# A change to a kernel

A Trainium2 kernel in raw Bass for eight cores. Each change is traced through the code before it is run; then its result is given, and at the end why.

## The inputs

From the reference program:

~~~python
D_MODEL = 1024
BATCH = 16
SEQ = 256
DEPTH = 2
DEC_BATCH = 8
DEC_SEQ = 1024
PAST_LEN = 512
GRID_W = 64
N_EVEN = (DEPTH + 1) // 2
N_ODD = DEPTH // 2
D_MIX = D_MODEL
D_FF = 4 * D_MODEL
EPS = 1e-6
GLA_HEADS = 4
GLA_DK_HEAD = (D_MODEL // 2) // GLA_HEADS
GLA_DV_HEAD = (3 * D_MODEL // 4) // GLA_HEADS
GLA_DK = GLA_HEADS * GLA_DK_HEAD
GLA_DV = GLA_HEADS * GLA_DV_HEAD
GLA_LOWRANK = 16
GLA_TAU = 16.0
GLA_CHUNK = 64
FNET_WIDTH = D_MIX - GLA_DV
FNET_GROUPS = 4
FNET_GROUP_DIM = FNET_WIDTH // FNET_GROUPS
EV_SIZES = (GLA_DK, GLA_DK, GLA_DV, GLA_DV, GLA_LOWRANK, GLA_LOWRANK, FNET_WIDTH)
EV_IN = sum(EV_SIZES)
GMLP_WIDTH = D_MIX // 2
GMLP_GROUPS = 4
GMLP_GROUP_DIM = GMLP_WIDTH // GMLP_GROUPS
GMLP_CHUNK = 128
CONV_WIDTH = D_MIX - GMLP_WIDTH
CONV_K = 3
OD_SIZES = (2 * GMLP_WIDTH, CONV_WIDTH, CONV_WIDTH, CONV_WIDTH)
OD_IN = sum(OD_SIZES)
N_MOD = 6
kernel_name = "hybrid_diffusion_gla_fnet_gmlp_shortconv_step"
def setup_inputs(seed: int = 0) -> dict:
    key = jax.random.key(seed)
    ks = iter(jax.random.split(key, 40))
    nrm = lambda shape, s: jax.random.normal(next(ks), shape, jnp.float32) * s
    D = D_MODEL
    st_shape = (DEC_BATCH, N_EVEN, GLA_HEADS, GLA_DK_HEAD, GLA_DV_HEAD)
    return {
        "x_prompt": nrm((BATCH, SEQ, D), 1.0),
        "x_sample": nrm((DEC_BATCH, DEC_SEQ, D), 1.0),
        "state_gla_fwd": nrm(st_shape, 0.5),
        "state_gla_bwd": nrm(st_shape, 0.5),
        "c": nrm((DEC_BATCH, D), 1.0),
        "c_ctx": nrm((D,), 1.0),
        "ada_w": nrm((DEPTH, D, N_MOD * D), 0.5 * D ** -0.5),
        "ada_b": nrm((DEPTH, N_MOD * D), 0.02),
        "norm_mix_g": 1.0 + nrm((DEPTH, D), 0.02),
        "norm_ffn_g": 1.0 + nrm((DEPTH, D), 0.02),
        "ffn_w1": nrm((DEPTH, D, D_FF), D ** -0.5),
        "ffn_w2": nrm((DEPTH, D_FF, D), D_FF ** -0.5),
        "ev_w_in": nrm((N_EVEN, D, EV_IN), D ** -0.5),
        "ev_w_out": nrm((N_EVEN, D_MIX, D), D_MIX ** -0.5),
        "gla_w2_f": nrm((N_EVEN, GLA_LOWRANK, GLA_DK), GLA_LOWRANK ** -0.5),
        "gla_b2_f": nrm((N_EVEN, GLA_DK), 0.5),
        "gla_w2_b": nrm((N_EVEN, GLA_LOWRANK, GLA_DK), GLA_LOWRANK ** -0.5),
        "gla_b2_b": nrm((N_EVEN, GLA_DK), 0.5),
        "gla_norm_g": 1.0 + nrm((N_EVEN, GLA_DV_HEAD), 0.02),
        "od_w_in": nrm((N_ODD, D, OD_IN), D ** -0.5),
        "od_w_out": nrm((N_ODD, D_MIX, D), D_MIX ** -0.5),
        "gmlp_ws": nrm((N_ODD, GMLP_GROUPS, GMLP_CHUNK, GMLP_CHUNK), GMLP_CHUNK ** -0.5),
        "gmlp_b": 1.0 + nrm((N_ODD, GMLP_GROUPS, GMLP_CHUNK), 0.02),
        "conv_w": nrm((N_ODD, CONV_K, CONV_WIDTH), CONV_K ** -0.5),
        "final_norm_g": 1.0 + nrm((D,), 0.02),
    }
~~~

## The kernel

This version passes the check below. Parts that the changes do not touch are left out, as marked.

~~~python
import contextlib
import numpy as np
import concourse.bass as bass
import concourse.mybir as mybir
from concourse.bass_utils import run_bass_kernel_spmd
F32 = mybir.dt.float32
BF16 = mybir.dt.bfloat16
AF = mybir.ActivationFunctionType
ALU = mybir.AluOpType
NCORES = 8
D = 1024
NSLOT = 3
T_ALL = 1536
NMB = 3
EPS = 1e-6
MO = (2, 0, 1)
XP = (2, 0, 1)
def _consts():
# ... lines 19 to 23 left out
    s = np.arange(128)[:, None]
    t = np.arange(128)[None, :]
    cb = np.zeros((128, CB_W2), np.float32)
    cb[:, CB_ID:CB_ID + 128] = np.eye(128)
    cb[:, CB_TRI:CB_TRI + 128] = (s <= t) / 16.0
    cb[:, CB_TRI + 128:CB_TRI + 256] = (s >= t) / 16.0
    cb[:, CB_MASK:CB_MASK + 128] = (s <= t)
    cb[:, CB_MASK + 128:CB_MASK + 256] = (s >= t)
# ... lines 32 to 39 stand in the diff
        sc = 1.0 / np.sqrt(64.0 * L)
        return (np.cos(ang) * sc).astype(np.float32), (-np.sin(ang) * sc).astype(np.float32)
    p = np.arange(128)
    d = np.zeros((128, 2, 8, 512), np.float32)
    for par in range(2):
        for jj in range(4):
            cc, ss = trig(2 * (128 * jj + p) + par, np.arange(512), 1024)
# ... lines 47 to 50 left out
    for jj in range(2):
# ... lines 52 to 56 left out
CB_ID, CB_TRI, CB_MASK, CB_CS, CB_W2, CB_WST, CB_N = 0, 128, 384, 640, 896, 1920, 2432
# ... lines 58 to 64 left out
        self.at = {k: (i + 1) * step for i, k in enumerate(order or [])}
    def done(self, key):
        self.count += self.step
        if self.fixed:
            assert self.at[key] == self.count, (key, self.at[key], self.count)
        else:
            assert key not in self.at, key
            self.at[key] = self.count
        return self.sem, self.step
class Queue:
    def __init__(self, engine):
        self.engine = engine
        self.passed = {}
        self.due = None
    def wait_ge(self, event, key):
        value = event.at[key]
        if self.passed.get(event, 0) >= value:
            return
        if self.due:
            self.engine.wait_ge(*self.due)
        self.passed[event] = value
        self.due = (event.sem, value)
# ... lines 87 to 95 left out
def build():
# ... lines 97 to 125 left out
    with contextlib.ExitStack() as es:
        def sb(name, shape, dt=F32):
            return es.enter_context(nc.sbuf_tensor("sb_" + name, list(shape), dt))
        def event(name, order=None, step=1):
            return Event(nc, es, name, order, step)
# ... lines 131 to 133 left out
        A = sb("A", [128, 24576], BF16)
        B = sb("B", [128, 8256], BF16)
        hT = sb("hT", [128, 8, T_ALL], BF16)
        slots = [sb("slot%d" % i, [128, 8192], BF16) for i in range(NSLOT)]
        cb = sb("cb", [128, CB_N], BF16)
# ... lines 139 to 153 left out
        rsum = sb("rsum", [128, 7 * 16])
        psf = [es.enter_context(nc.psum_tensor("psf%d" % i, [128, 512], F32)) for i in range(8)]
        xall = X[:].bitcast(F32).rearrange("p (m c t) -> p m c t", m=NMB, c=8)
# ... lines 157 to 163 stand in the diff
            return cb[0:64, CB_W2 + d * 512 + h * 128:CB_W2 + d * 512 + (h + 1) * 128]
        def wsT(g):
            return cb[:, CB_WST + g * 128:CB_WST + (g + 1) * 128]
        def msl(m):
            return slice(m * 512, (m + 1) * 512)
        def tsl(j):
            return slice(j * 128, (j + 1) * 128)
# ... lines 171 to 184 left out
        aa, n_a = carve(A, [("sg", 9216), ("xcs", 6144), ("qe1", 3072), ("ke1", 3072), ("lr", 1536), ("eb1", 1024),
                            ("junk", 192), ("ssq", 96), ("lns", 96), ("rs", 96)])
        assert n_a <= 24576, n_a
        ba, n_b = carve(B, [("sp1", 4608), ("S", 6 * 384), ("eb2", 1024), ("ats1", 256)])
        assert n_b <= 8256, n_b
# ... lines 190 to 197 stand in the diff
        v_ = [xa["v%d" % i].rearrange("p (j n) -> p j n", j=12) for i in range(2)]
        qe = [t.rearrange("p (s b t) -> p s b t", s=6, b=2) for t in (xa["qe0"], aa["qe1"])]
        ke = [t.rearrange("p (s b t) -> p s b t", s=6, b=2) for t in (xa["ke0"], aa["ke1"])]
        spv = [t.rearrange("p (d j n) -> p d j n", d=2, j=12) for t in (xa["sp0"], ba["sp1"])]
        ktk = [xa["kt0"], xa["kt1"]]
        eb = [t.bitcast(F32) for t in (xa["eb0"], aa["eb1"], ba["eb2"])]
# ... lines 204 to 252 left out
        for k, (stage, first, each) in enumerate((
                (0, 12, 1), (0, 20, 1), (1, 8, 1), (1, 16, 1), (2, 0, 2), (2, 4, 2), (2, 8, 2), (3, 0, 2), (3, 4, 2),
                (3, 8, 2), (4, 0, 1), (4, 8, 1), (4, 16, 1), (5, 0, 1))):
            for n in range(8):
                g = first + n // each
                at = (stage, g) if stage in (2, 3, 6, 7) or g < 24 else (stage + 1, g - 24)
                SUMS_AT.setdefault(at, []).append((k, n))
        SUMS = [(k, n) for k in HALVES for n in range(8)]
# ... lines 261 to 311 left out
        LASTB = MO[2]
# ... lines 313 to 343 left out
        d_pp, d_cb, d_cbw, d_wst, d_gbs = (landing("d_" + nm, [nm]) for nm in ("pp", "cb", "cbw", "wst", "gbs"))
# ... lines 345 to 353 left out
        d_ck = [landing("d_ck%d" % c, ["ada", "rows"]) for c in range(8)]
# ... lines 355 to 357 left out
        a_sc, a_table = event("a_sc", [0]), event("a_table", [0])
        a_sq = event("a_sq", SQ0 + SQ1)
        NORMS = [(n, m, 0) for n in range(5) for m in MO] + [(4, LASTB, 1)]
# ... lines 361 to 368 stand in the diff
        a_v = event("a_v", [u[1:] for u in FILL if u[0] == "v"])
        a_ea, a_la, a_eb, a_enb = (event(nm, GS) for nm in ("a_ea", "a_la", "a_eb", "a_enb"))
        a_ss = event("a_ss", [(u, jj) for u in P2 for jj in range(2)])
        a_l2, a_rs = event("a_l2", P2), event("a_rs", P2)
        TR = [u[1] for it in range(NG + 5) for u in EARLY[it] + LATER[it] if u[0] == "tr"] + [6, 7]
        a_tr = event("a_tr", TR)
        a_gs, a_gl = event("a_gs", [u[1:] for u in DFT[:4]]), event("a_gl", range(2))
        PRE = [("lr", MO[1]), ("fin", MO[1], 0), ("fin", MO[1], 1)] + [("sg", 4 * MO[1] + k) for k in range(4)]
        partial = {u: slots[0][:, i * 1024:(i + 1) * 1024].bitcast(F32) for i, u in enumerate(PRE)}
        a_pre, v_sa = event("a_pre", PRE), event("v_sa", [u[1] for u in PRE if u[0] == "sg"])
        MORE = PRE[0:3]
        v_more = event("v_more", MORE)
        W1G = [(l, hf, b, m, oc) for l in range(2) for hf in range(2) for b in range(2) for m in MO for oc in range(8)]
        a_relu = event("a_relu", W1G)
# ... lines 383 to 389 stand in the diff
        v_pm, v_pg = event("v_pm", range(8)), event("v_pg", range(8))
# ... lines 391 to 400 stand in the diff
                              if not (SORD[G % 6] == 3 and n == 1)])
        v_msk, v_att = event("v_msk", P2), event("v_att", P2)
        v_og = event("v_og", [(u, jj) for u in P2 for jj in range(2)])
        v_gl = event("v_gl", [(c2, i) for c2 in range(2) for i in range(2)])
# ... lines 405 to 422 left out
        FIN = [(m, c, 0) for m in MO[:2] for c in range(8)] + [(LASTB, c, part) for part in range(2) for c in (range(1, 8, 2), (3, 7))[part]]
        v_y = event("v_y", FIN)
        a_xg = event("a_xg", [(c, part) for part in range(2) for c in range(8)])
        p_sp = event("p_sp", [(G, n, blk) for G in GS for n in range(2) for blk in range(2)
                              if not (n == 0 and SORD[G % 6] >= 4)])
# ... lines 428 to 435 stand in the diff
        psum = {}
        slot_end = {}
        class Banks:
# ... lines 439 to 441 left out
            def take(self, key, event_, done_key):
                bank = self.banks[self.n % len(self.banks)]
                self.n += 1
                if bank in emptied:
                    PE.wait_ge(*emptied[bank])
                emptied[bank] = (event_, done_key)
                psum[key] = psf[bank]
                return psum[key]
        emptied = {}
        main, aux = Banks(range(6)), Banks((6, 7))
# ... lines 452 to 466 left out
        def tensor_program():
            mm = nc.tensor.matmul
            def stat0(m, c):
# ... lines 470 to 473 left out
                PE(mm(psum["st", 0, m][:], onesb[:], B[:, i * 512:(i + 1) * 512], start=c == 0, stop=c == 7)).then_inc(*t_st.done((0, m, c)))
            def stat(n, m, part=0):
# ... lines 476 to 483 left out
                i.then_inc(*t_st.done((n, m, part)))
            def ada(l, b):
# ... lines 486 to 494 left out
                i.then_inc(*t_ada.done((l, b)))
# ... lines 496 to 506 left out
            def idle_matmuls(ps, n):
                PE.wait_ge(d_cb, "cb")
                for _ in range(n):
                    PE(mm(ps[:], onesb[:], cb[:, 0:512], start=True, stop=True))
            PE.wait_ge(v_set, 4)
            PE.wait_ge(a_row, 0)
            for i in range(4):
                ps = main.take(("cb", i), a_cb, i)
                PE(mm(ps[:], onesb[0:1, :], srow[:, i * 512:(i + 1) * 512], start=True, stop=True)).then_inc(*t_cb.done(i))
            for c in range(8):
                stat0(2, c)
# ... lines 518 to 532 stand in the diff
                for kc in range(4):
                    PE.wait_ge(*h_done(0, MO[1], kc))
                    i = project(u, ps, kc, kc == 0, kc == 3)
                i.then_inc(*t_pre.done(u))
            def next_three(u):
                ps = aux.take(("more", u), v_more, u)
# ... lines 539 to 544 left out
            for kc in range(8):
                for u in PRE_AHEAD.get(kc, ()):
                    first_half(u)
# ... lines 548 to 554 stand in the diff
                for b in range(2):
                    for k in range(8):
# ... lines 557 to 563 stand in the diff
                PE.wait_ge(v_h, (0, 2, kc))
                for u in FIRST:
                    i = project(u, psum[u], kc, kc == 0, kc == 7)
                    if kc == 7 and u[0] == "lr":
                        i.then_inc(*t_lr.done(2))
                    elif kc == 7 and u[0] == "fin":
                        i.then_inc(*t_fin.done(u[1:]))
                    elif kc == 7:
                        i.then_inc(*t_sg.done(("a", u[1])))
# ... lines 573 to 577 left out
            def by_chunks():
                for u in CHUNKWISE:
                    (main if u in CHUNKWISE[:2] else aux).take(u, *FREED[u[0]](u))
                for kc in range(8):
                    PE.wait_ge(*h_done(0, LASTB, kc))
                    for u in CHUNKWISE:
                        i = project(u, psum[u], kc, kc == 0, kc == 7)
                        if kc == 7 and u[0] == "lr":
                            i.then_inc(*t_lr.done(LASTB))
                        elif kc == 7 and u[0] == "fin":
                            i.then_inc(*t_fin.done(u[1:]))
                        elif kc == 7:
                            i.then_inc(*t_sg.done(("a", u[1])))
            for m, unit in UNITS:
# ... lines 592 to 598 stand in the diff
                    if unit == 1:
                        by_chunks()
                    continue
                if unit == 1 and m != 2:
                    ps = main.take(("lr", m), v_lr, m)
                    for kc in half:
                        PE.wait_ge(*h_done(0, m, kc))
                        i_ = project(("lr", m), ps, kc, kc == half[0], kc == 7)
# ... lines 607 to 613 stand in the diff
                    i_.then_inc(*t_fin.done((m, c2)))
                elif 4 <= unit < 8 and 4 * m + unit - 4 not in (8, 9, 10):
                    j = 4 * m + unit - 4
                    ps = main.take(("sg", j), a_sg, ("a", j))
                    for kc in half:
# ... lines 619 to 637 stand in the diff
                    PE.wait_ge(d_gb, 1)
                    for jj in range(2):
                        for kc in range(8):
                            PE.wait_ge(*h_done(0, m, kc))
                            i_ = PE(mm(ps[:, jj * 256:(jj + 1) * 256], hT[:, kc, tsl(2 * g + jj)], wGb[kc],
                                       start=kc == 0, stop=kc == 7))
                    i_.then_inc(*t_sg.done(("b", g)))
# ... lines 645 to 677 left out
            def fill(u):
                kind = u[0]
                if kind == "q":
                    _, h, m = u
                    ps = quick.take(u, a_q, (h, m))
                    channels(ps[:], head_weight(h), 0, 128, 0, m).then_inc(*t_q.done((h, m)))
                elif kind == "k":
                    _, h, m = u
                    ps = quick.take(u, v_k, (h, m))
                    channels(ps[:], head_weight(h), 128, 128, 0, m).then_inc(*t_k.done((h, m)))
                elif kind == "v":
# ... lines 689 to 693 left out
                    i.then_inc(*t_v.done((h, g)))
                    if h == 1 and g == 2:
                        slot_end["evH01"] = (t_v, (h, g))
                elif kind == "gs":
# ... lines 698 to 707 stand in the diff
                elif kind == "gl":
                    _, c2, par = u
# ... lines 710 to 719 stand in the diff
                elif kind == "out":
                    out_projection(0, u[1], u[2], quick)
                else:
                    out_transposes(u[1])
            def out_transposes(j):
                ps = quick.take(("tr", j), a_tr, j)
# ... lines 726 to 730 left out
            def gate_logits(G):
# ... lines 732 to 738 left out
                i.then_inc(*t_a.done(G))
            def decay_sums(G):
# ... lines 741 to 747 left out
                i.then_inc(*t_b.done(G))
            def key_transposes(G):
# ... lines 750 to 757 left out
                i.then_inc(*t_tr.done(G))
            def state_products(G):
# ... lines 760 to 764 left out
                for n in range(halves):
                    for blk, (d, g) in enumerate(blocks(s)):
                        jj = n if d == 0 else 1 - n
                        PE.wait_ge(a_v, (h, g))
                        PE(mm(pss[blk][:, n * 192:(n + 1) * 192], kt[:, blk, jj, :], v_[h % 2][:, 2 * g + jj, :],
                              start=True, stop=True)).then_inc(*t_u.done((G, n, blk)))
            def scores(h, g):
# ... lines 772 to 779 left out
                i.then_inc(*t_sc.done((h, g)))
            def outputs(h, g):
                par = h % 2
                at = ats[P2.index((h, g)) % 2]
# ... lines 784 to 797 left out
                i.then_inc(*t_o.done((h, g)))
# ... lines 799 to 899 left out
        def gpsimd_program():
            dma = nc.gpsimd.dma_start
            def load(name):
                slot, n, src = W[name]
                at = in_slot[slot].index(name)
# ... lines 905 to 907 left out
            def load_half(k):
# ... lines 909 to 912 left out
                at = k % 2 * 4096
# ... lines 914 to 925 left out
            def added(n, m, c, part):
# ... lines 927 to 937 left out
                if key == last_add(n, m, part):
                    out = sum_tile(n, m)
                    at = NORMS.index((n, m, 0))
# ... lines 941 to 955 left out
            def carried_states(G):
                h, s = head_of(G)
                par = h % 2
# ... lines 959 to 1106 left out
        def scalar_program():
# ... lines 1108 to 1326 left out
            ACT.wait_ge(t_o, (3, 3))
# ... lines 1328 to 1336 left out
            for mi, m in enumerate(MO):
                for oc in range(8):
# ... lines 1339 to 1345 left out
                    if oc < 4:
                        ACT.wait_ge(t_gbc, (m, oc))
                        ACT(nc.scalar.copy(out=gbT[:, oc, msl(m)], in_=psum["gbc", m, oc][:])).then_inc(*a_gb.done((m, oc)))
            for oc in range(4):
                for m in MO:
                    ACT.wait_ge(t_gu, (oc, m))
                    act(uT[:, oc, msl(m)], psum["gu", oc, m][:], AF.Gelu_apprx_tanh).then_inc(*a_u.done((oc, m)))
# ... lines 1353 to 1361 left out
        def vector_program():
            def tt(out, a, b, op):
                return DVE(nc.vector.tensor_tensor(out=out, in0=a, in1=b, op=op))
            def stt(out, a, scalar, b, op0, op1):
                return DVE(nc.vector.scalar_tensor_tensor(out=out, in0=a, scalar=scalar, in1=b, op0=op0, op1=op1))
            def copy(out, in_):
                return DVE(nc.vector.tensor_copy(out, in_))
            def row_sum(k, n):
                i, oc, at = k // 2, 4 * (k % 2) + n // 2, SUMS.index((k, n))
# ... lines 1371 to 1373 left out
                if at >= 2:
                    DVE.wait_ge(v_sum, SUMS[at - 2])
# ... lines 1376 to 1380 left out
            def modulation(l, b):
# ... lines 1382 to 1386 left out
                else:
                    DVE.wait_ge(t_ada, (l, b))
                    raw = psum["ada", l, b][:, 0:16]
                DVE.wait_ge(d_pp, "pp")
                tt(modT[l][:, b * 8:(b + 1) * 8, :], raw.rearrange("p (c k) -> p c k", k=2),
                   pp[:, a0:a0 + 8].unsqueeze(2).to_broadcast([128, 8, 2]), ALU.add).then_inc(*v_mod.done((l, b)))
                if b in (1, 4):
# ... lines 1394 to 1396 left out
                    stt(gscT[l][:, wh, :, :], modT[l][:, b * 8:(b + 1) * 8, :], 1.0,
                        pp[:, g0:g0 + 8].unsqueeze(2).to_broadcast([128, 8, 2]), ALU.add, ALU.mult).then_inc(*v_gsc.done((l, wh)))
            def unit_rms(m, c):
                DVE.wait_ge(a_root, (0, m, 0))
                DVE.wait_ge(*x_done(m, c))
                tt(xT[m][:, c, :], xT[m][:, c, :], rstd[:], ALU.mult).then_inc(*v_xh.done((m, c)))
            def scale(n, m, c):
# ... lines 1404 to 1414 left out
                stt(ntm[c % 2][:], xT[m][:, c, :], gscT[l][:, wh, c, CI[m]:CI[m] + 1], rstd[:], ALU.mult,
                    ALU.mult).then_inc(*v_nt.done((n, m, c)))
# ... lines 1417 to 1419 left out
            DVE(nc.vector.memset(onesb[:], 1.0 / 1024)).then_inc(*v_set.done(0))
            DVE(nc.vector.memset(cst[:, 0:1], EPS)).then_inc(*v_set.done(1))
            DVE(nc.vector.memset(cst[:, 1:2], 1.0)).then_inc(*v_set.done(2))
# ... lines 1423 to 1428 stand in the diff
                    unit_rms(2, c0)
                sh_sc = modT[0][:, c:c + 9:8, :]
                DVE.wait_ge(t_ck, c)
                DVE.wait_ge(d_pp, "pp")
                tt(sh_sc, psum["ck", c][:, 0:4].rearrange("p (b k) -> p b k", b=2),
                   pp[:, PP_ADAB + c:PP_ADAB + c + 9:8].unsqueeze(2).to_broadcast([128, 2, 2]), ALU.add).then_inc(*v_pm.done(c))
                DVE.wait_ge(v_pm, c)
                DVE(nc.vector.tensor_scalar(out=gscT[0][:, 0, c, :], in0=modT[0][:, 8 + c, :], scalar1=1.0,
                                            scalar2=pp[:, PP_GMIX + c:PP_GMIX + c + 1], op0=ALU.add,
                                            op1=ALU.mult)).then_inc(*v_pg.done(c))
                DVE.wait_ge(v_pg, c)
# ... lines 1440 to 1445 stand in the diff
                    for u in MORE:
                        rows = slice(0, 32 if u[0] == "lr" else 128)
                        DVE.wait_ge(t_more, u)
                        DVE.wait_ge(a_pre, u)
                        tt(partial[u][rows, :], psum["more", u][rows, :], partial[u][rows, :], ALU.add).then_inc(*v_more.done(u))
            for m, unit in UNITS:
                if unit == 1:
                    DVE.wait_ge(t_lr, m)
                    if m == MO[1]:
                        DVE.wait_ge(v_more, ("lr", m))
                        tt(lrT[0:32, msl(m)], psum["lr", m][0:32, :], partial["lr", m][0:32, :], ALU.add).then_inc(*v_lr.done(m))
                    else:
                        copy(lrT[0:32, msl(m)], psum["lr", m][0:32, :]).then_inc(*v_lr.done(m))
# ... lines 1459 to 1481 stand in the diff
            def out_residual(l, m, oc):
                DVE.wait_ge(t_out, (l, m, oc))
# ... lines 1484 to 1496 left out
            def decayed(G):
                h, s = head_of(G)
                par = h % 2
# ... lines 1500 to 1504 left out
                tt(ke[par][:, s, :, :], qview(k_[par], s), n3, ALU.mult).then_inc(*v_ke.done(G))
                DVE.wait_ge(a_q, (h, m))
                tt(qe[par][:, s, :, :], qview(q_[par], s), e3, ALU.mult).then_inc(*v_qe.done(G))
            def key_copy(G):
                DVE.wait_ge(t_tr, G)
                if G >= 2:
                    DVE.wait_ge(t_u, (G - 2, 0 if SORD[(G - 2) % 6] == 3 else 1, 1))
                copy(ktk[G % 2], psum["kt", G][:].bitcast(BF16)[:, 0:512]).then_inc(*v_kt.done(G))
            def state_steps(G):
                h, s = head_of(G)
                k = 0 if s < 4 else s - 3
                for n in range(1 if s == 3 else 2):
                    for blk, (d, g) in enumerate(blocks(s)):
                        u = psum["u", G, blk][:, n * 192:(n + 1) * 192]
                        DVE.wait_ge(t_u, (G, 0 if s == 3 else 1, blk))
                        if s >= 4:
                            if n == 0:
                                if G:
                                    DVE.wait_ge(p_sp, ((G - 1 if s == 5 else G - 5), 1, blk))
                                copy(SC[:, d, :], u).then_inc(*v_st.done((G, n, blk)))
# ... lines 1525 to 1529 left out
                        else:
                            p = 2 * s + n
                            src, dst = SL[d][p % 3], SL[d][(p + 1) % 3]
                            if s == 0 and n == 0:
                                DVE.wait_ge(d_s0[d], h)
                                tt(dst, src, u, ALU.add).then_inc(*v_st.done((G, n, blk)))
# ... lines 1536 to 1539 left out
                            if p >= 2:
                                q = p - 2
                                Gq = h * 6 + SORD.index(q // 2)
                                DVE.wait_ge(p_sp, (Gq, q % 2, [i for i, (dd, _) in enumerate(blocks(q // 2)) if dd == d][0]))
                        dec, ready = decay(G, n, blk, d)
                        DVE.wait_ge(a_eb, ready)
                        stt(dst, src, dec, u, ALU.mult, ALU.add).then_inc(*v_st.done((G, n, blk)))
            def mask(h, g):
                i = P2.index((h, g))
                a4 = att[i % 2][:].rearrange("p (j d t) -> p j d t", j=2, d=2)
                DVE.wait_ge(t_sc, (h, g))
                tt(att[i % 2][:].rearrange("p (j n) -> p j n", j=2), psum["sc", h, g][:].rearrange("p (j n) -> p j n", j=2),
                   mask2.unsqueeze(1).to_broadcast([128, 2, 256]), ALU.mult).then_inc(*v_msk.done((h, g)))
                DVE.wait_ge(v_msk, (h, g))
                if i >= 2:
                    DVE.wait_ge(t_o, P2[i - 2])
                tt(ats[i % 2][:].rearrange("p (j t) -> p j t", j=2), a4[:, :, 0, :], a4[:, :, 1, :],
                   ALU.add).then_inc(*v_att.done((h, g)))
            def gated(h, g):
                c0 = h * 12 + 2 * g
                DVE.wait_ge(a_rs, (h, g))
                for jj in range(2):
                    o = sg[:, 2 * g + jj, h * 192:(h + 1) * 192]
                    stt(o, psum["o", h, g][:, jj * 192:(jj + 1) * 192], rs_t[:, c0 + jj:c0 + jj + 1], o, ALU.mult,
                        ALU.mult).then_inc(*v_og.done(((h, g), jj)))
            def fill(u):
                kind = u[0]
                if kind == "k":
                    _, h, m = u
                    DVE.wait_ge(t_k, (h, m))
                    copy(k_[h % 2][:, msl(m)], psum[u][:]).then_inc(*v_k.done((h, m)))
                elif kind == "gl" and u[2]:
                    c2 = u[1]
                    DVE.wait_ge(t_dft, ("gl", c2, 1))
                    DVE.wait_ge(a_gl, c2)
                    for i, op in enumerate((ALU.add, ALU.subtract)):
                        tt(hT[:, 6 + c2, msl(i)], dtmp[c2], psum["gl", c2, 1][:], op).then_inc(*v_gl.done((c2, i)))
# ... lines 1577 to 1615 left out
            def ffn(l):
                n = 2 + 2 * l
                for hf in range(2):
                    for b in range(2):
                        for mi, m in enumerate(MO):
                            for oc in range(8):
# ... lines 1622 to 1627 left out
                                tt(aT[:, b * 8 + oc, msl(m)], t, t, ALU.mult).then_inc(*v_sqr.done(key))
# ... lines 1629 to 1650 left out
            def last_block(c0, c1, part):
                cs = PARTS[part]
                DVE.wait_ge(a_root, (4, LASTB, part))
                DVE.wait_ge(a_xg, (c1, part))
                x = xT[LASTB][:, c0:c1 + 1, cs]
                tt(x, x, ntm[0][:, cs].unsqueeze(1).to_broadcast([128, c1 + 1 - c0, cs.stop - cs.start]),
                   ALU.mult).then_inc(*v_y.done((LASTB, c1, part)))
            def final(m, c, part=0):
# ... lines 1659 to 1662 left out
                stt(xT[m][:, c, cs], xT[m][:, c, cs], pp[:, PP_GFIN + c:PP_GFIN + c + 1], root_tile(4, m)[:, cs], ALU.mult,
                    ALU.mult).then_inc(*v_y.done(key))
# ... lines 1665 to 1669 left out
            for mi, m in enumerate(MO):
                for oc in range(8):
# ... lines 1672 to 1676 left out
                    if oc >= 4:
                        DVE.wait_ge(t_gbc, (m, oc))
                        copy(gcT[:, oc - 4, msl(m)], psum["gbc", m, oc][:]).then_inc(*v_gc.done((m, oc - 4)))
            def cw(oc, k):
                return pp[:, PP_CONV + oc * 3 + k:PP_CONV + oc * 3 + k + 1]
            for oc in range(4):
                z, ac = zs[oc % 2], accs[oc % 2]
                for m in MO:
                    DVE.wait_ge(t_z, (oc, m))
                    DVE.wait_ge(v_gc, (m, oc))
                    tt(z[:, msl(m)], psum["z", oc, m][:], gcT[:, oc, msl(m)], ALU.mult).then_inc(*v_z.done((oc, m)))
                DVE.wait_ge(v_z, (oc, MO[2]))
                DVE(nc.vector.tensor_scalar(out=ac, in0=z, scalar1=cw(oc, 1), scalar2=None, op0=ALU.mult)).then_inc(*v_cv.done((oc, 0)))
                i = 0
                for a, b, rw in ((0, 1024, 64), (1024, 1536, 256)):
# ... lines 1692 to 1694 left out
                    stt(a3[:, :, 1:rw], z3[:, :, 0:rw - 1], cw(oc, 0), a3[:, :, 1:rw], ALU.mult, ALU.add).then_inc(*v_cv.done((oc, i + 1)))
                    DVE.wait_ge(v_cv, (oc, i + 1))
                    stt(a3[:, :, 0:rw - 1], z3[:, :, 1:rw], cw(oc, 2), a3[:, :, 0:rw - 1], ALU.mult, ALU.add).then_inc(*v_cv.done((oc, i + 2)))
# ... lines 1698 to 1700 left out
                tt(gbT[:, oc, :], ac, gbT[:, oc, :], ALU.mult).then_inc(*v_cv.done((oc, 5)))
            def spatial(j):
# ... lines 1703 to 1705 left out
                tt(t[:], psum["gm", j][:], gbt, ALU.add).then_inc(*v_ga.done(j))
                DVE.wait_ge(a_u, (3, j // 4))
                DVE.wait_ge(v_ga, j)
                tt(hT[:, 0:4, tsl(j)], t[:].rearrange("p (g t) -> p g t", g=4), uT[:, :, tsl(j)], ALU.mult).then_inc(*v_gm.done(j))
# ... lines 1710 to 1731 left out
def _kmaj(w):
    k = w.shape[0] // 128
    return np.ascontiguousarray(w.reshape(k, 128, w.shape[1]).transpose(1, 0, 2).reshape(128, k * w.shape[1]))
def make_in_maps(inputs, consts):
# ... lines 1736 to 1749 left out
    cbw[32, 0:512] = f(inputs["gla_b2_f"])[0]
    cbw[16:32, 512:1024] = f(inputs["gla_w2_b"])[0]
    cbw[32, 512:1024] = f(inputs["gla_b2_b"])[0]
    wst = np.ascontiguousarray(f(inputs["gmlp_ws"])[0].transpose(2, 0, 1).reshape(128, 512))
    gbs = np.ascontiguousarray(np.broadcast_to(f(inputs["gmlp_b"])[0].reshape(1, 512), (128, 512)))
    ew = f(inputs["ev_w_in"])[0]
    ow = f(inputs["od_w_in"])[0]
# ... lines 1757 to 1762 stand in the diff
        adaw=np.stack([_kmaj(aw[0][:, b * 1024:(b + 1) * 1024]) for b in (2, 3, 4)]),
        adat=np.stack([np.ascontiguousarray(aw[l][:, b * 1024:(b + 1) * 1024].T.reshape(2, 4, 128, 1024).transpose(0, 2, 1, 3)).reshape(2, 128, 4096)
# ... lines 1765 to 1771 stand in the diff
                               for hf in range(2)]) for l in range(2)]),
        dft=consts["dft"],
    )
    maps = []
    for i in range(NCORES):
        cond = np.stack([c_ctx, c[i]], axis=0)
        m = dict(shared)
# ... lines 1779 to 1802 left out
~~~

## The check

Each version is built for the chip and then run in the instruction-level simulator with its race detector on. The run must end, and the outputs must be finite and agree with the reference within bounds. A version can fail by a data race, a semaphore race, a deadlock, NaN or inf, wrong values, a read of memory that it has not written, or a refusal by the build. The simulator fills memory that was never written with NaN and refuses most reads of bytes that still belong to an earlier tile.

## Change 1, to the kernel above

~~~diff
--- before.py
+++ after.py
@@ -32,8 +32,8 @@
     a = np.arange(64)
     ang = 2 * np.pi * ((a[:, None] * a[None, :]) % 64) / 64.0
     for g in range(2):
-        cb[g * 64:(g + 1) * 64, CB_CS + g * 64:CB_CS + (g + 1) * 64] = np.cos(ang)
-        cb[g * 64:(g + 1) * 64, CB_CS + 128 + g * 64:CB_CS + 128 + (g + 1) * 64] = np.sin(ang)
+        cb[g * 64:(g + 1) * 64, CB_CS + g * 64:CB_CS + g * 64 + 33] = np.cos(ang)[:, 0:33]
+        cb[g * 64:(g + 1) * 64, CB_CS + g * 64 + 33:CB_CS + (g + 1) * 64] = np.sin(ang)[:, 1:32]
     c["cbc"] = pack(cb)
     def trig(rows_, cols_, L):
         ang = 2 * np.pi * ((rows_[:, None] * cols_[None, :]) % L).astype(np.float64) / L
@@ -157,7 +157,7 @@
         xT = [xall[:, XP[m]] for m in range(NMB)]
         identb = cb[:, CB_ID:CB_ID + 128]
         mask2 = cb[:, CB_MASK:CB_MASK + 256]
-        cs64 = cb[:, CB_CS:CB_CS + 256]
+        cs64 = cb[:, CB_CS:CB_CS + 128]
         def tri(d):
             return cb[:, CB_TRI + d * 128:CB_TRI + (d + 1) * 128]
         def w2aug(d, h):
@@ -190,8 +190,11 @@
         crow = A[0:1, 0:4096].bitcast(F32)
         srow = A[0:1, 4096:6144]
         lrT = aa["lr"]
-        finT = aa["qe1"].rearrange("p (c t) -> p c t", c=2)
-        xcs = aa["xcs"].rearrange("p (j c n) -> p j c n", j=12, c=2)
+        wF = aa["qe1"][:, 0:2048].rearrange("p (k n) -> p k n", k=8)
+        xcs = aa["xcs"].rearrange("p (j k n) -> p j k n", j=12, k=2)
+        def pair_of(m, i):
+            at = 2 * m + i
+            return xcs[:, at:at + 5:4, :, :] if m < 2 else xcs[:, 2 * at:2 * at + 2, :, :]
         sg = aa["sg"].rearrange("p (j n) -> p j n", j=12)
         q_ = [xa["q0"], xa["q1"]]
         k_ = [xa["k0"], xa["k1"]]
@@ -361,8 +364,8 @@
         a_ln, a_root = event("a_ln", NORMS), event("a_root", NORMS)
         H_ACT = [(n, m, c) for n in range(4) for m in MO for c in range(8) if not (n == 0 and m == 2)]
         a_h = event("a_h", H_ACT)
-        UNITS = ([(m, unit) for m in MO[:2] for unit in range(1, 12)] + [(m, unit) for m in MO[:2] for unit in (12, 13)] +
-                 [(LASTB, unit) for unit in range(1, 14)])
+        UNITS = ([(m, unit) for m in MO[:2] for unit in range(1, 8)] + [(m, unit) for m in MO[:2] for unit in (12, 13)] +
+                 [(LASTB, unit) for unit in (*range(1, 8), 12, 13)])
         a_sg = event("a_sg", [("a", 4 * m + unit - 4) if unit < 8 else ("b", 2 * m + unit - 12) for m, unit in UNITS
                               if 4 <= unit < 8 or unit >= 12])
         a_q = event("a_q", [u[1:] for u in FILL if u[0] == "q"])
@@ -383,7 +386,7 @@
         a_gb = event("a_gb", [(m, oc) for m in MO for oc in range(4)])
         a_u = event("a_u", [(oc, m) for oc in range(4) for m in MO])
         a_v1 = event("a_v1", JORD)
-        v_set = event("v_set", range(5))
+        v_set = event("v_set", range(6))
         ADA = [(0, 2), (0, 3), (0, 4)] + LATE
         v_mod = event("v_mod", ADA)
         v_gsc = event("v_gsc", [(0, 1), (1, 0), (1, 1)])
@@ -391,10 +394,10 @@
         v_xh = event("v_xh", [(m, c) for m in MO for c in range(8)])
         v_h = event("v_h", [(0, 2, c) for c in range(8)])
         v_lr = event("v_lr", MO)
-        v_fin = event("v_fin", [(m, c2) for m in MO for c2 in range(2)])
-        def xcs_of(m):
-            return [(e * 4 + g if m < 2 else 2 * g + e) for g in (2 * m, 2 * m + 1) for e in range(2)]
-        v_xcs = event("v_xcs", [j for m in MO for j in xcs_of(m)])
+        v_wf = event("v_wf", range(8))
+        FIN_ORDER = [(m, i) for m in dict.fromkeys(u[0] for u in UNITS) for i in range(2)]
+        v_xa = event("v_xa", [(u, k) for u in FIN_ORDER for k in range(2)])
+        v_xcs = event("v_xcs", [(u, k) for u in FIN_ORDER for k in range(2)])
         v_k = event("v_k", [u[1:] for u in FILL if u[0] == "k"])
         v_ke, v_qe, v_kt = (event(nm, GS) for nm in ("v_ke", "v_qe", "v_kt"))
         v_st = event("v_st", [(G, n, blk) for G in GS for n in range(2) for blk in range(2)
@@ -428,8 +431,8 @@
         p_ac = event("p_ac", ADDS)
         p_sx = event("p_sx", [(G, blk) for G in GS if SORD[G % 6] >= 4 for blk in range(2)])
         t_ck, t_cb, t_pre, t_more = event("t_ck"), event("t_cb"), event("t_pre"), event("t_more")
-        t_st, t_ada, t_lr, t_fin, t_sg, t_xcs, t_q, t_k, t_v, t_a, t_b, t_tr, t_u, t_sc, t_o = (
-            event("t_" + nm) for nm in ("st", "ada", "lr", "fin", "sg", "xcs", "q", "k", "v", "a", "b", "tr", "u", "sc", "o"))
+        t_st, t_ada, t_lr, t_fin, t_sg, t_wf, t_q, t_k, t_v, t_a, t_b, t_tr, t_u, t_sc, t_o = (
+            event("t_" + nm) for nm in ("st", "ada", "lr", "fin", "sg", "wf", "q", "k", "v", "a", "b", "tr", "u", "sc", "o"))
         t_og, t_dft, t_out, t_w1, t_w2, t_gbc, t_z, t_gu, t_gv, t_gm = (
             event("t_" + nm) for nm in ("og", "dft", "out", "w1", "w2", "gbc", "z", "gu", "gv", "gm"))
         PE, ACT, DVE, POOL, SP = (Queue(e) for e in (nc.tensor, nc.scalar, nc.vector, nc.gpsimd, nc.sync))
@@ -518,15 +521,20 @@
             wE = slots[2][:, 0:6400].rearrange("p (k n) -> p k n", k=8)
             wC, wG = wE[:, :, 0:288], wE[:, :, 288:800]
             wGb = [prod[kc // 4][:, kc % 4 * 256:(kc % 4 + 1) * 256] for kc in range(8)]
-            FIRST = [("lr", 2), ("fin", 2, 0), ("fin", 2, 1), ("sg", 8), ("sg", 9), ("sg", 10)]
-            FREED = {"lr": lambda u: (v_lr, u[1]), "fin": lambda u: (v_fin, u[1:]), "sg": lambda u: (a_sg, ("a", u[1]))}
+            FIRST = [("lr", 2), ("sg", 8), ("sg", 9), ("sg", 10), ("fin", 2, 0), ("fin", 2, 1)]
+            FREED = {"lr": lambda u: (v_lr, u[1]), "fin": lambda u: (v_xa, (u[1:], 1)), "sg": lambda u: (a_sg, ("a", u[1]))}
             for u in FIRST:
                 main.take(u, *FREED[u[0]](u))
             def project(u, ps, kc, start, stop):
                 if u[0] == "lr":
                     return PE(mm(ps[0:32, :], wC[:, kc, 0:32], hT[:, kc, msl(u[1])], start=start, stop=stop))
                 if u[0] == "fin":
-                    return PE(mm(ps[:], wC[:, kc, 32 + u[2] * 128:160 + u[2] * 128], hT[:, kc, msl(u[1])], start=start, stop=stop))
+                    at = 512 * u[1] + 256 * u[2]
+                    PE.wait_ge(v_wf, kc)
+                    for e in range(2):
+                        tok = slice(at + e, at + 256, 2) if u[1] < 2 else slice(at + 128 * e, at + 128 * e + 128)
+                        i = PE(mm(ps[:, e * 256:(e + 1) * 256], hT[:, kc, tok], wF[:, kc, :], start=start and e == 0, stop=stop))
+                    return i
                 return PE(mm(ps[:], hT[:, kc, tsl(u[1])], wG[:, kc, :], start=start, stop=stop))
             def first_half(u):
                 ps = aux.take(("pre", u), a_pre, u)
@@ -548,7 +556,7 @@
                 if kc == 7:
                     for u in MORE:
                         next_three(u)
-                ps = aux.take(("ck", kc), v_pm, kc)
+                ps = aux.take(("ck", kc), v_wf, kc)
                 w = slots[kc // 4][:, kc % 4 * 2048:(kc % 4 + 1) * 2048].rearrange("p (k n) -> p k n", k=8)
                 PE.wait_ge(d_ck[kc], "rows")
                 PE.wait_ge(a_sc, 0)
@@ -557,7 +565,12 @@
                         i = PE(mm(ps[:, b * 2:b * 2 + 2], w[:, k, b * 128:(b + 1) * 128], scT[:, k * 2:k * 2 + 2],
                                   start=k == 0, stop=k == 7))
                 i.then_inc(*t_ck.done(kc))
+                PE.wait_ge(d_cb, "cb")
+                for i_ in range(2):
+                    i = PE(mm(ps[:, 256 + i_ * 128:384 + i_ * 128], wC[:, kc, 32 + i_ * 128:160 + i_ * 128], cs64, start=True, stop=True))
+                i.then_inc(*t_wf.done(kc))
                 if kc == 1:
+                    PE.wait_ge(v_wf, kc - 1)
                     idle_matmuls(psum["ck", kc - 1], 5)
                 for u in PRE_BEHIND.get(kc, ()):
                     first_half(u)
@@ -592,7 +605,7 @@
                 half = range(8)
                 if m == MO[1]:
                     half = range(7, 8) if unit < 4 else range(4, 8)
-                if (m, unit) == (MO[1], 8):
+                if (m, unit) == (2, 12):
                     for c in range(8):
                         stat0(LASTB, c)
                 if m == LASTB and unit <= 4:
@@ -607,7 +620,7 @@
                     i_.then_inc(*t_lr.done(m))
                 elif unit in (2, 3) and m != 2:
                     c2 = unit - 2
-                    ps = main.take(("fin", m, c2), v_fin, (m, c2))
+                    ps = main.take(("fin", m, c2), *FREED["fin"](("fin", m, c2)))
                     for kc in half:
                         PE.wait_ge(*h_done(0, m, kc))
                         i_ = project(("fin", m, c2), ps, kc, kc == half[0], kc == 7)
@@ -619,19 +632,6 @@
                         PE.wait_ge(*h_done(0, m, kc))
                         i_ = project(("sg", j), ps, kc, kc == half[0], kc == 7)
                     i_.then_inc(*t_sg.done(("a", j)))
-                elif 8 <= unit < 12:
-                    j = xcs_of(m)[unit - 8]
-                    ps = main.take(("xcs", j), v_xcs, j)
-                    PE.wait_ge(v_fin, (m, 1))
-                    PE.wait_ge(d_cb, "cb")
-                    for c2 in range(2):
-                        if m < 2:
-                            e, g = j // 4, j % 4
-                            lt = finT[:, c2, 256 * g + e:256 * (g + 1):2]
-                        else:
-                            lt = finT[:, c2, tsl(j)]
-                        i_ = PE(mm(ps[:, c2 * 256:(c2 + 1) * 256], lt, cs64, start=True, stop=True))
-                    i_.then_inc(*t_xcs.done(j))
                 elif unit >= 12:
                     g = 2 * m + unit - 12
                     ps = main.take(("sgb", g), a_sg, ("b", g))
@@ -698,10 +698,10 @@
                     _, sq_, c2 = u
                     d256 = slots[2][:, 7168:8192].rearrange("p (j k n) -> p j k n", j=2, k=2)
                     ps = quick.take(u, a_gs, (sq_, c2))
-                    PE.wait_ge(v_xcs, 11)
+                    PE.wait_ge(v_xcs, ((2, 1), 1))
                     for jj in range(2):
                         for k in range(2):
-                            i = PE(mm(ps[:, 0:256], xcs[:, 8 + 2 * sq_ + jj, c2, k * 128:(k + 1) * 128], d256[:, jj, k, :],
+                            i = PE(mm(ps[:, 0:256], xcs[:, 8 + 2 * sq_ + jj, k, c2 * 128:(c2 + 1) * 128], d256[:, jj, k, :],
                                       start=jj == 0 and k == 0, stop=jj == 1 and k == 1))
                     i.then_inc(*t_dft.done(u))
                     slot_end["evH23"] = (t_dft, u)
@@ -710,10 +710,10 @@
                     dv = slots[1][:].rearrange("p (k j t) -> p k j t", k=2, j=8)
                     ps = quick.take(u, *((v_gl, (c2, 1)) if par else (a_gl, c2)))
                     PE.wait_ge(d_dft, "dft")
-                    PE.wait_ge(v_xcs, 7)
+                    PE.wait_ge(v_xcs, ((LASTB, 1), 1))
                     for jq in range(4):
                         for k in range(2):
-                            i = PE(mm(ps[:], xcs[:, par * 4 + jq, c2, k * 128:(k + 1) * 128], dv[:, k, par * 4 + jq, :],
+                            i = PE(mm(ps[:], xcs[:, par * 4 + jq, k, c2 * 128:(c2 + 1) * 128], dv[:, k, par * 4 + jq, :],
                                       start=jq == 0 and k == 0, stop=jq == 3 and k == 1))
                     i.then_inc(*t_dft.done(u))
                     slot_end["dft"] = (t_dft, u)
@@ -1423,6 +1423,7 @@
             DVE(nc.vector.memset(lrT[32:64, :], 0.0)).then_inc(*v_set.done(3))
             DVE.wait_ge(v_set, 3)
             DVE(nc.vector.memset(lrT[32:33, :], 1.0)).then_inc(*v_set.done(4))
+            DVE(nc.vector.memset(xcs[:, :, 1, :].rearrange("p j (g a b) -> p j (g a) b", a=2, b=32)[:, :, :, 0:1], 0.0)).then_inc(*v_set.done(5))
             unit_rms(2, 0)
             for c in range(8):
                 for c0 in ((1,), (2, 3, 4, 5), (6, 7), (), (), (), (), ())[c]:
@@ -1440,6 +1441,8 @@
                 DVE(nc.vector.tensor_scalar(out=hT[:, c, msl(2)], in0=xT[2][:, c, :], scalar1=gscT[0][:, 0, c, 0:1],
                                             scalar2=modT[0][:, c, 0:1], op0=ALU.mult,
                                             op1=ALU.add)).then_inc(*v_h.done((0, 2, c)))
+                DVE.wait_ge(t_wf, c)
+                copy(wF[:, c, :], psum["ck", c][:, 256:512]).then_inc(*v_wf.done(c))
                 for c0 in {2: range(4), 3: range(4, 8)}.get(c, ()):
                     unit_rms(0, c0)
                 if c == 6:
@@ -1459,23 +1462,29 @@
                 elif unit < 4:
                     u = ("fin", m, unit - 2)
                     DVE.wait_ge(t_fin, u[1:])
+                    out = pair_of(m, unit - 2).rearrange("p e k (g n) -> p e k g n", g=4)
+                    ps4 = psum[u][:].rearrange("p (e g n) -> p e g n", e=2, g=4)
                     if m == MO[1]:
                         DVE.wait_ge(v_more, u)
-                        tt(finT[:, u[2], msl(m)], psum[u][:], partial[u], ALU.add).then_inc(*v_fin.done(u[1:]))
+                        pa4 = partial[u].rearrange("p (e g n) -> p e g n", e=2, g=4)
+                        for k, (a, b) in enumerate(((0, 33), (33, 64))):
+                            tt(out[:, :, k, :, k:k + b - a], ps4[:, :, :, a:b], pa4[:, :, :, a:b], ALU.add).then_inc(*v_xa.done((u[1:], k)))
                     else:
-                        copy(finT[:, u[2], msl(m)], psum[u][:]).then_inc(*v_fin.done(u[1:]))
+                        for k, (a, b) in enumerate(((0, 33), (33, 64))):
+                            copy(out[:, :, k, :, k:k + b - a], ps4[:, :, :, a:b]).then_inc(*v_xa.done((u[1:], k)))
+                    DVE.wait_ge(v_xa, (u[1:], 1))
+                    copy(out[:, :, 0, :, 33:64], out[:, :, 0, :, 1:32]).then_inc(*v_xcs.done((u[1:], 0)))
+                    DVE.wait_ge(v_set, 5)
+                    DVE(nc.vector.tensor_scalar(out=out[:, :, 1, :, 33:64], in0=out[:, :, 1, :, 1:32], scalar1=-1.0, scalar2=None,
+                                                op0=ALU.mult)).then_inc(*v_xcs.done((u[1:], 1)))
                 elif unit < 8 and m == MO[1]:
                     u = ("sg", 4 * m + unit - 4)
                     DVE.wait_ge(t_sg, ("a", u[1]))
                     DVE.wait_ge(a_pre, u)
                     tt(psum[u][:], psum[u][:], partial[u], ALU.add).then_inc(*v_sa.done(u[1]))
-                elif 8 <= unit < 12:
-                    j = xcs_of(m)[unit - 8]
-                    DVE.wait_ge(t_xcs, j)
-                    copy(xcs[:, j, :, :], psum["xcs", j][:].rearrange("p (c n) -> p c n", c=2)).then_inc(*v_xcs.done(j))
-                    if (m, unit) == (MO[1], 11):
-                        for c in range(8):
-                            unit_rms(LASTB, c)
+                if (m, unit) == (MO[1], 7):
+                    for c in range(8):
+                        unit_rms(LASTB, c)
             def residual(key, l, b, m, oc, ps, cs=slice(0, 512)):
                 stt(xT[m][:, oc, cs], ps[:, cs], modT[l][:, b * 8 + oc, CI[m]:CI[m] + 1], xT[m][:, oc, cs], ALU.mult,
                     ALU.add).then_inc(*v_res.done(key))
@@ -1757,6 +1766,8 @@
     w1 = f(inputs["ffn_w1"]); w2 = f(inputs["ffn_w2"]); aw = f(inputs["ada_w"])
     evH = [_kmaj(np.concatenate([ew[:, h * 128:(h + 1) * 128], ew[:, 512 + h * 128:512 + (h + 1) * 128],
                                           ew[:, 1024 + h * 192:1024 + (h + 1) * 192]], axis=1)) for h in range(4)]
+    freq = np.concatenate([np.arange(33), np.arange(63, 32, -1)])
+    out_rows = np.concatenate([np.arange(768)] + [768 + g * 64 + freq for g in range(4)])
     shared = dict(
         gbs=gbs, cbc=consts["cbc"], cbw=cbw, wst=wst,
         evH01=np.concatenate(evH[0:2], axis=1), evH23=np.concatenate(evH[2:4] + [consts["dft256"]], axis=1),
@@ -1765,7 +1776,9 @@
                        for l, b in [(0, 5)] + [(1, k) for k in range(6)]]),
         adap=np.stack([_kmaj(np.concatenate([aw[0][:, b * 1024 + o * 128:b * 1024 + (o + 1) * 128] for b in range(2)], axis=1))
                        for o in range(8)]),
-        evE=np.concatenate([ew[:, 2560:2848], ew[:, 1792:2304]], axis=1).reshape(8, 128, 800), evGb=_kmaj(ew[:, 2304:2560]), evO=_kmaj(f(inputs["ev_w_out"])[0]),
+        evE=np.concatenate([ew[:, 2560:2592].reshape(8, 128, 32),
+                            ew[:, 2592:2848].reshape(8, 128, 2, 128).transpose(0, 3, 2, 1).reshape(8, 128, 256),
+                            ew[:, 1792:2304].reshape(8, 128, 512)], axis=2), evGb=_kmaj(ew[:, 2304:2560]), evO=_kmaj(f(inputs["ev_w_out"])[0][out_rows]),
         odG=_kmaj(ow[:, 1024:2048]), odH=_kmaj(ow[:, 2048:2560]), odUV=_kmaj(ow[:, 0:1024]), odO=_kmaj(f(inputs["od_w_out"])[0]),
         w1=np.stack([np.stack([_kmaj(w1[l][:, b * 1024:(b + 1) * 1024]) for b in range(4)]) for l in range(2)]),
         w2=np.stack([np.stack([np.stack([_kmaj(w2[l][hf * 2048:(hf + 1) * 2048, b * 512:(b + 1) * 512]) for b in range(2)])
~~~

### Trace

Step 1. The hunks in order.
- `_consts`: `CB_CS` holds 33 cosine and 31 sine columns per group.
- `cs64` narrows to 128 columns.
- `finT` becomes `wF` in `qe1`. `xcs` becomes (j, k, n), and `pair_of` is new.
- `UNITS` drops units 8 to 11.
- `v_set` has six keys. `v_wf`, `v_xa` and a new `v_xcs` appear; `v_fin` goes, and `t_xcs` becomes `t_wf`.
- `FIRST`, `FREED` and `project("fin")` change.
- The `ck` bank gains columns 256:512, and its release moves to `v_wf`. The idle matmuls gain a wait.
- `stat0(LASTB)` moves to unit (2,12).
- `gs` and `gl` index `xcs` anew.
- DVE gets a memset, the `wF` copy and four writes per fin unit; `unit_rms(LASTB)` moves.
- Host: `evE` has a transposed fin part, and the `ev_w_out` rows are permuted.

Step 2. Is the folded weight right? `ew[:, 2592:2848].reshape(8,128,2,128).transpose(0,3,2,1)` gives [kc, channel, i, d]. So `wC[:, kc, 32+i*128:160+i*128]` has channel on partitions and d on columns, and its `lhsT.T @ cs64` is [d, 128] for pair i. Columns 256+128i hold it, and `wF[:, kc, :]` is [d, 256] with four groups of 64. The `evE` width is 32+256+512 = 800. The fold holds.

Step 3. Frequencies. Position n < 33 is cos n, and positions 33 to 63 are sin 1 to 31. DVE writes k=0 at 0:33 and k=1 at 1:32. It copies 1:32 to 33:64 and negates the sine copy. The host order is `arange(33)` then `arange(63, 32, -1)`, so position 33 is frequency 63: cos 63 = cos 1 and sin 63 = -sin 1. Columns 0 and 32 of k=1 are zeros from the memset, whose `(g a b)` split with b=32 picks exactly those two. `out_rows` permutes the output weights alike. The values agree.

Step 4. Tokens. For m=0, i=1, e=1: at=256 and tok is 257:512:2, 128 tokens, stored in j = 1+4 = 5. The old form had e=1, g=1 and j=5. For m=2, i=1: at=1280, e=1 gives 1408:1536, and j=11. `xcs[:, at:at+5:4]` picks two tiles. Each operand has three free dimensions, with one PSUM input in the `tt` form. The placement is sound.

Step 5. PSUM accumulation in `project("fin")`. At kc=0, e=0 starts and clears the bank's bits. Then e=1 has `start=False` and overwrites on clear bits. Later chunks accumulate in both halves. The Trainium skill's PSUM page states just this idiom for disjoint columns, so as far as these bits go both sums survive.

Step 6. Do the fin projections wait for `wF`? `PE.wait_ge(v_wf, kc)` precedes both matmuls. The DVE copy waits `t_wf` and sits after `v_h` of the same c. `first_half` needs v_wf 0 to 3, and its schedule tables are left out. `next_three` at kc=7 precedes ck 7; its chunk lines are left out, but the final half starts at 7. If it stops at 6, DVE has issued `v_wf` 6 before it waits on `t_more` in its c=6 block. No cycle shows in the printed lines.

Step 7. Overwrite of `wF`. `qe1` is rewritten by `decayed` for h odd after `DVE.wait_ge(a_q, (h, m))`. That follows a q projection issued on PE after the fin projections, and matmuls complete in program order. Early users of those bytes of A, beyond `crow` and `srow` in columns 0:6144, are not printed. `xcs` starts at 9216, clear of them.

Step 8. Event order. `FIN_ORDER` is m = 2, 0, 1. DVE emits xa 0, xa 1, xcs 0, xcs 1 per unit, matching the fixed lists. `gs` waits `((2,1),1)`, value 4, and `gl` waits the last key, 12. The memset is ordered before each k=1 increment by `DVE.wait_ge(v_set, 5)`. `FREED` uses key 1 of `v_xa`, whose count covers both reads.

Step 9. The moved statistics. DVE at (0,7) finishes `v_sa` for 3, then waits `a_root` for LASTB. PE reaches (2,12) without needing later DVE work. The ACT lines that emit this norm are left out, so nothing rests on them.

Step 10. The `ck` bank, kc=0. PE writes columns 0:4 and increments with `i.then_inc(*t_ck.done(kc))`. Next in PE order, with only a `d_cb` wait, come two matmuls into `ps[:, 256 + i_ * 128:384 + i_ * 128]` of the same bank, then `t_wf`. DVE does `DVE.wait_ge(t_ck, c)` and reads `psum["ck", c][:, 0:4]`. Question: does anything order that read against the two matmuls? PE waits for no DVE event between `t_ck` and them. DVE waits for `t_wf` only later, before the `wF` copy. So read and writes are unordered, on 128 partitions of one 2 KiB bank, in each of eight trips.

Step 11. Do disjoint columns excuse it? The PSUM page says a PE write and a VectorE read of the same bank and quadrant collide at any addresses, and it asks for a semaphore guard by bank. Timing does not keep them apart either: the two 128-column matmuls follow immediately, about 107 ns each on a cold array, while DVE is released by the preceding increment. Elsewhere the kernel avoids this: `state_steps` waits for the last `t_u` of a bank before reading its first half.

Step 12. The neighbouring idle matmuls. At kc=1 they overwrite the ck 0 bank after `PE.wait_ge(v_wf, kc - 1)`, and DVE's reads of ck 0 precede that copy. This access is closed. `aux.take(("ck", kc), v_wf, kc)` likewise holds reuse until the last read.

Step 13. Weighing. Arithmetic, indices, event counts and the visible waits hold. A fault remains: the `t_ck` increment fires with two more writes to its bank still to come, unordered with the DVE read from the first trip on. The bytes are disjoint, so values would survive a byte-only checker. That, and the unseen ACT lines, leave some doubt. The forecast is a data race in the form of a PSUM bank conflict at ck 0.

Verdict before the run: it fails with a data race (chance of passing: 38 in 100).

### Result

The version failed with a data race.

~~~text
PsumBankConflict: PSUM bank conflict (core 0): DVE READ(psf7) and the earlier PE WRITE(psf7) both use PSUM bank 7, partitions 0-31, and nothing orders them: the earlier instruction is PE instruction #30 and engine DVE is only synchronized with PE instructions through #28.
Prior Instruction I-78 :  PE Matmult out=[dt.float32@psf7_set+384:[[512, 128], [1, 128]]] in=[dt.bfloat16@sb_cb_set+640:[[2432, 128], [1, 128]], dt.bfloat16@sb_slot2_set+160:[[8192, 128], [1, 128]]] start_tensor_calc=True stop_tensor_calc=True tile_size=(128, 128) tile_position=(0, 0)  update:S[t_wf]++1
Current Instruction I-7898 : DVE TensorTensor wait:S[d_pp]>=16 out=[dt.float32@sb_modT0_set:[[96, 128], [16, 2], [1, 2]]] in=[dt.float32@psf7_set:[[512, 128], [1, 4]], dt.float32@sb_pp_set+32:[[170, 128], [8, 2], [0, 2]]] op=AluOpType.add  update:S[v_pm]++1
~~~

## Why change 1 failed

Another version passed the same check. Against the failing version (the hunks that bear on the fault; 2 others are left out):

~~~diff
--- before.py
+++ after.py
@@ -559,16 +559,15 @@
                 ps = aux.take(("ck", kc), v_wf, kc)
                 w = slots[kc // 4][:, kc % 4 * 2048:(kc % 4 + 1) * 2048].rearrange("p (k n) -> p k n", k=8)
                 PE.wait_ge(d_ck[kc], "rows")
+                PE.wait_ge(d_cb, "cb")
+                for i_ in range(2):
+                    PE(mm(ps[:, 256 + i_ * 128:384 + i_ * 128], wC[:, kc, 32 + i_ * 128:160 + i_ * 128], cs64, start=True, stop=True))
                 PE.wait_ge(a_sc, 0)
                 for b in range(2):
                     for k in range(8):
                         i = PE(mm(ps[:, b * 2:b * 2 + 2], w[:, k, b * 128:(b + 1) * 128], scT[:, k * 2:k * 2 + 2],
                                   start=k == 0, stop=k == 7))
                 i.then_inc(*t_ck.done(kc))
-                PE.wait_ge(d_cb, "cb")
-                for i_ in range(2):
-                    i = PE(mm(ps[:, 256 + i_ * 128:384 + i_ * 128], wC[:, kc, 32 + i_ * 128:160 + i_ * 128], cs64, start=True, stop=True))
-                i.then_inc(*t_wf.done(kc))
                 if kc == 1:
                     PE.wait_ge(v_wf, kc - 1)
                     idle_matmuls(psum["ck", kc - 1], 5)
@@ -1441,7 +1440,6 @@
                 DVE(nc.vector.tensor_scalar(out=hT[:, c, msl(2)], in0=xT[2][:, c, :], scalar1=gscT[0][:, 0, c, 0:1],
                                             scalar2=modT[0][:, c, 0:1], op0=ALU.mult,
                                             op1=ALU.add)).then_inc(*v_h.done((0, 2, c)))
-                DVE.wait_ge(t_wf, c)
                 copy(wF[:, c, :], psum["ck", c][:, 256:512]).then_inc(*v_wf.done(c))
                 for c0 in {2: range(4), 3: range(4, 8)}.get(c, ()):
                     unit_rms(0, c0)
~~~

The message reports the first trip. PE increments `t_ck` on the last `ck` matmul and then, with only a `d_cb` wait, issues two matmuls into `ps[:, 256 + i_ * 128:384 + i_ * 128]` of the same bank. DVE, released by `t_ck`, reads `psum["ck", c][:, 0:4]` for the modulation add. It is synchronized through PE #28. The two added matmuls follow, and the second is #30, writing `psf7_set+384` (256 + 128) on 128 partitions. DVE's `t_wf` wait comes only later, before the `wF` copy, so nothing orders the read against these writes.

The deciding rule comes from the message and the Trainium skill's PSUM page: PE write and DVE read must be ordered per bank and quadrant, whatever the columns. Before the change nothing wrote that bank between `t_ck` and DVE's `v_pm`, which released it.

The repair issues both fold matmuls before the `ck` ones, so `t_ck` sits on the last write to the bank. Matmuls complete in program order, so that one wait covers both DVE reads, and `t_wf` can go. This is a cure. The skill page says an overlap raises `PSUM_COLLISION` and mostly returns wrong read data, so a chip would be exposed too (not run).

The trace in hindsight. Step 10 decided it, and step 11 rightly refused the excuse of disjoint columns. The recount agrees: the bank, the columns 256 and 384, and the missing DVE event between `t_ck` and the fold matmuls. Steps 6, 7 and 9 rested partly on left-out lines (the PRE schedule, early users of A, the ACT norm). The printed hunks of the passing version leave those parts alone, and the simulator found no fault in that version; that settles nothing about the chip.

To carry over. When a change adds matmuls to a PSUM bank and quadrant that already has a consumer, check that what this consumer waits for covers the last write there (as an increment on that write or on a later matmul does), or that PE waits for the consumer's read before it writes there again, even if the new columns are disjoint.
